# A change to a kernel

A Trainium2 kernel in Tile. Each change is traced through the code before it is run; then its result is given, and at the end why.

## The inputs

From the reference program:

~~~python
D_MODEL = 1024
BATCH = 1
SEQ = 1024
DEPTH = 1
EPS = 1e-6
POOL_WINDOWS = (2, 4, 8, 16)
N_POOL_GROUPS = len(POOL_WINDOWS)
POOL_WIDTH = D_MODEL // 2
POOL_GC = POOL_WIDTH // N_POOL_GROUPS
HEAD_DIM = 64
N_Q_HEADS = (D_MODEL // 2) // HEAD_DIM
N_KV_HEADS = 2
GROUP = N_Q_HEADS // N_KV_HEADS
ATTN_WIDTH = N_Q_HEADS * HEAD_DIM
KV_WIDTH = N_KV_HEADS * HEAD_DIM
WINDOW = 128
BLOCK = 128
NEG_INF = -1e30
ROPE_THETA = 500000.0
ROT_DIM = HEAD_DIM // 4
N_BRANCHES = 2
GATE_WIDTH = N_BRANCHES * D_MODEL
IN_SPLITS = (POOL_WIDTH, POOL_WIDTH + ATTN_WIDTH, POOL_WIDTH + ATTN_WIDTH + KV_WIDTH,
             POOL_WIDTH + ATTN_WIDTH + 2 * KV_WIDTH)
IN_WIDTH = POOL_WIDTH + ATTN_WIDTH + 2 * KV_WIDTH + GATE_WIDTH
D_FF = 4 * D_MODEL
kernel_name = "hybrid_pool_swa_sink_gated_block"
_drawn_inputs = setup_inputs
def setup_inputs(seed: int = 0) -> dict:
    key = jax.random.key(seed)
    ks = jax.random.split(key, 16)
    nrm = jax.random.normal
    f32 = jnp.float32
    def gain(k):
        return 1.0 + 0.1 * nrm(k, (DEPTH, D_MODEL), f32)
    return {
        "x": nrm(ks[0], (BATCH, SEQ, D_MODEL), f32),
        "g_mix_pre": gain(ks[1]),
        "w_in": nrm(ks[2], (DEPTH, D_MODEL, IN_WIDTH), f32) * D_MODEL ** -0.5,
        "b_in": 0.02 * nrm(ks[3], (DEPTH, IN_WIDTH), f32),
        "w_pool": nrm(ks[4], (DEPTH, N_POOL_GROUPS, POOL_GC, POOL_GC), f32) * POOL_GC ** -0.5,
        "pool_scale": 1.0 + 0.1 * nrm(ks[5], (DEPTH, POOL_WIDTH), f32),
        "attn_sinks": 0.5 * nrm(ks[6], (DEPTH, N_Q_HEADS), f32),
        "w_branch_pool": nrm(ks[7], (DEPTH, POOL_WIDTH, D_MODEL), f32) * POOL_WIDTH ** -0.5,
        "w_branch_attn": nrm(ks[8], (DEPTH, ATTN_WIDTH, D_MODEL), f32) * ATTN_WIDTH ** -0.5,
        "w_out": nrm(ks[9], (DEPTH, D_MODEL, D_MODEL), f32) * D_MODEL ** -0.5,
        "g_mix_post": gain(ks[10]),
        "g_mlp_pre": gain(ks[11]),
        "w_up": nrm(ks[12], (DEPTH, D_MODEL, D_FF), f32) * D_MODEL ** -0.5,
        "w_down": nrm(ks[13], (DEPTH, D_FF, D_MODEL), f32) * D_FF ** -0.5,
        "g_mlp_post": gain(ks[14]),
    }
def setup_inputs(seed=0):
    import zlib
    import numpy as np
    out = dict(_drawn_inputs(seed))
    spreads = {}
    factors = {'b_in': 3.3, 'attn_sinks': 8.0}
    for name, (base, spread) in spreads.items():
        noise = np.random.default_rng([zlib.crc32(name.encode()), seed]).standard_normal(out[name].shape)
        drawn = base * np.exp(spread * noise) if base else spread * noise
        out[name] = __import__('jax').numpy.asarray(drawn.astype(out[name].dtype))
    for name, factor in factors.items():
        out[name] = (out[name] * factor).astype(out[name].dtype)
    return out
~~~

## The kernel

This version passes the check below. Parts that the changes do not touch are left out, as marked.

~~~python
import numpy as np
from contextlib import ExitStack
import concourse.bass as bass
import concourse.tile as tile
from concourse import mybir
from concourse._compat import with_exitstack
F32 = mybir.dt.float32
F32R = mybir.dt.float32r
AF = mybir.ActivationFunctionType
ALU = mybir.AluOpType
AX = mybir.AxisListType
P = 128
S = 1024
D = 1024
NT = S // P
NK = D // P
EPS = 1e-6
NEG = -1e30
WINDOWS = (2, 4, 8, 16)
NH = 8
HD = 64
ROT = 16
THETA = 500000.0
F = 4096
NF = F // P
HEAD_ORDER = (0, 4, 1, 5, 2, 6, 3, 7)
PASSES = ((0, 0), (0, 1), (1, 0))
C_ID = 0
C_MASK = C_ID + P
C_COS = C_MASK + 2 * P
C_SIN = C_COS + NT * 8
C_CNT = C_SIN + NT * 8
C_N = C_CNT + 16
V_G = 0
V_BU = V_G + 8
V_BG = V_BU + 4
V_PS = V_BG + 16
V_ONE = V_PS + 4
V_N = V_ONE + 1
@with_exitstack
def block_kernel(ctx: ExitStack, tc, xt, x, consts, vecs, sinks, b_qkv, g_post, g_mlp, g_mlp_post,
# ... lines 42 to 44 left out
    cp = ctx.enter_context(tc.tile_pool(name="cp", bufs=1))
    bcp = ctx.enter_context(tc.tile_pool(name="bcp", bufs=2))
    st = ctx.enter_context(tc.tile_pool(name="st", bufs=3))
    wp = ctx.enter_context(tc.tile_pool(name="wp", bufs=6))
    sp = ctx.enter_context(tc.tile_pool(name="sp", bufs=3))
    psa_pool = tc.tile_pool(name="psa", bufs=1, space=bass.MemoryType.PSUM)
# ... lines 51 to 53 left out
    def nm(s):
        cnt[0] += 1
        return f"{s}_{cnt[0]}"
    def stage(shape):
        return st.tile([P] + shape, F32, tag="st", name=nm("st"))
    def wslot(shape):
        return wp.tile([P] + shape, F32R, tag="wh", name=nm("wh"))
    yp_pool = tc.tile_pool(name="yy", bufs=4, side="right")
    yy = yp_pool.__enter__()
    ga_ = ctx.enter_context(tc.tile_pool(name="ga", bufs=6))
    ap_pool = tc.tile_pool(name="ap", bufs=1)
    ap_ = ap_pool.__enter__()
    def at(tag, bufs, shape, dt=F32):
        return ap_.tile([P] + shape, dt, tag=tag, name=nm(tag), bufs=bufs)
    def bank(tag, shape=None):
        return psum["pool"].tile([P] + (shape or [512]), F32, tag=tag, name=nm(tag), bufs=psum["bufs"][tag])
    def small(n=8, tag="sm"):
        return sp.tile([P, n], F32, tag=tag, name=nm(tag))
    def flat(t):
        return t.rearrange("p a b -> p (a b)")
    def f32(ap):
        return ap.bitcast(F32)
    def split(hi, lo, src, eng=dve, first=None):
        if first is None:
            act.copy(hi, src)
        else:
            first.tensor_copy(hi, src)
        eng.tensor_tensor(lo, src, f32(hi), ALU.subtract)
# ... lines 82 to 84 left out
        ms = small()
# ... lines 86 to 96 left out
    ROOT_D = D ** -0.5
    def rsqrt_sum(out_r, a, b, n=1):
        s = small()
        ms = small()
        if n == 1:
            act.activation(s[:, :1], a, AF.Sqrt, bias=b)
            dve.tensor_tensor(ms[:, :1], a, b, ALU.add)
        else:
            dve.tensor_tensor(ms[:, :n], a, b, ALU.add)
            act.activation(s[:, :n], ms[:, :n], AF.Sqrt)
        r = small()
        dve.reciprocal(r[:, :n], s[:, :n])
        t = small()
        if n == 1:
            dve.scalar_tensor_tensor(t[:, :1], r[:, :1], r[:, :1], ms[:, :1], ALU.mult, ALU.mult)
        else:
            dve.tensor_tensor(t[:, :n], r[:, :n], r[:, :n], ALU.mult)
            dve.tensor_tensor(t[:, :n], t[:, :n], ms[:, :n], ALU.mult)
        dve.tensor_scalar(t[:, :n], t[:, :n], -0.5, 1.5, ALU.mult, ALU.add)
        dve.tensor_tensor(out_r, r[:, :n], t[:, :n], ALU.mult)
    cst = cp.tile([P, C_N], F32, name="cst")
    vec = cp.tile([P, V_N], F32, name="vec")
    snk = cp.tile([P, NH], F32, name="snk")
    nsnk = cp.tile([P, NH], F32, name="nsnk")
    r1 = cp.tile([P, NT], F32, name="r1")
    eps = cp.tile([P, 1], F32, name="eps")
    zeros = cp.tile([P, P], F32R, name="zeros")
# ... lines 124 to 127 left out
    pad = sp.tile([P, 32], F32, name="pad", bufs=1)
# ... lines 129 to 135 left out
    def bcast(src, n):
        t = bcp.tile([P, 1024], F32, tag="bc", name=nm("bc"))
        nc.sync.dma_start(t[:, :n], src.unsqueeze(0).broadcast_to([P, n]))
        return t
    xpool = tc.tile_pool(name="xp", bufs=16, side="right", reuse_waits="tile")
# ... lines 141 to 143 left out
    def mm_q(n, k, bq):
        for j, (xh, h) in enumerate(PASSES):
            pe.matmul(bq, xs_[k][n // 4][:, xh, n % 4 * P:(n % 4 + 1) * P], wq[k][:, h, :],
                      start=k == 0 and j == 0, stop=k == NK - 1 and j == 2)
    def bkv_of(n):
        return bkv[n // 2 * 2][:, n % 2, :] if n < 4 else bkv[n][:, 0, :]
    def mm_kv(n, k, joint=False):
        for j, (xh, h) in enumerate(PASSES):
            pe.matmul(bkv_of(n), xs_[k][n // 4][:, xh, n % 4 * P:(n % 4 + 1) * P],
                      wkv[k // 2][:, h, k % 2, :], start=k == 0 and j == 0 and not (joint and n % 2),
                      stop=k == NK - 1 and j == 2 and not (joint and n % 2 == 0))
# ... lines 155 to 158 left out
    for j in range(8):
        pe.matmul(bz, zeros, zeros.unsqueeze(1).broadcast_to([P, 4, P]), start=j == 0, stop=j == 7)
    def scaled(t, xs, gk, th, a, b):
        src = xs[:, th * 512 + a:th * 512 + b]
        act.activation(t[:, 0, a:b], src, AF.Identity, scale=gk)
        dve.scalar_tensor_tensor(t[:, 1, a:b], src, gk, f32(t[:, 0, a:b]), ALU.mult, ALU.subtract)
    later = []
    ssq = small()
    def square_row(n):
        t = at(*(("qkv", 3) if n % 2 == 0 else ("s4", 4)), [S])
        nc.sync.dma_start(t, x[n])
        act.activation(t, t, AF.Square, accum_out=ssq[:, n:n + 1])
    for k in range(NK):
        xs = at("s4", 4, [S])
# ... lines 173 to 189 left out
        halves_ = [xp.tile([P, 2, 512], F32R, tag="x", name=nm("x")) for _ in range(2)]
        gk = vec[:, V_G + k:V_G + k + 1]
        q = wslot([2, 512]) if k < 6 else ga_.tile([P, 2, 512], F32R, tag="ga", name=nm("wq"))
        if k % 2 == 0:
            wkv.append(ga_.tile([P, 2, 2, 256], F32R, tag="ga", name=nm("wkv")))
# ... lines 195 to 227 left out
    def tf_of(n):
        if n not in tfs:
            tfs[n] = flat(yy.tile([P, 2, 512], F32, tag="y", name=nm("tf"))) if n in (2, 3, 7) else at("qkv", 3, [1024])
        return tfs[n]
    def pre_q(n):
        dve.scalar_tensor_tensor(tf_of(n)[:, :512], bq[n], r1[:, n:n + 1], bq_b[:, :512], ALU.mult, ALU.add)
    def pre_kv(n):
        dve.scalar_tensor_tensor(tf_of(n)[:, 512:768], bkv_of(n), r1[:, n:n + 1], bq_b[:, 512:768], ALU.mult, ALU.add)
    def rotate(n):
# ... lines 237 to 242 left out
        b = sp.tile([P, 10, 2, 8], F32, tag="rb", name=nm("rb"), bufs=1)
# ... lines 244 to 249 left out
    def split_v(src, tag, bufs):
        t = at(tag, bufs, [6, HD], F32R)
        pool.memset(f32(t[:, ::5, :]), 0.0)
        split(t[:, 1::3, :], t[:, 2:4, :], src, pool, pool)
        return flat(t)
# ... lines 255 to 275 left out
    SCALE = HD ** -0.5
    def wide(ap):
        return ap.unsqueeze(1).unsqueeze(1).broadcast_to([P, 2, 2, P])
    def score_all(n):
        for g in range(2):
            score(n, g)
# ... lines 282 to 299 left out
    def score_prev(n, g):
        s4, other = prev.pop((n, g))
        dve.copy_predicated(s4, wide(from_prev), other)
    def softmax_max(n):
        s8 = scores[n].rearrange("p a b k -> p (a b) k")
        nmx, es, den = (sp.tile([P, NH], F32, tag=t, name=nm(t)) for t in ("nmx", "es", "den"))
        dve.tensor_reduce(nmx, s8, AX.X, ALU.max)
        dve.scalar_tensor_tensor(nmx, nmx, -SCALE, nsnk, ALU.mult, ALU.min)
        dve.tensor_tensor(es, snk, nmx, ALU.add)
        soft[n] = s8, nmx, es, den
    def softmax_exp(n, heads):
        s8, nmx, es, den = soft[n]
        if heads[0] == 0:
            act.activation(es, es, AF.Exp)
        for h in heads:
            act.activation(s8[:, h], s8[:, h], AF.Exp, scale=SCALE, bias=nmx[:, h:h + 1], accum_out=den[:, h:h + 1])
    def softmax_scale(n):
        s8, nmx, es, den = soft.pop(n)
        dve.tensor_tensor(den, den, es, ALU.add)
        dve.reciprocal(den, den)
        dve.tensor_tensor(s8, s8, den.unsqueeze(2).broadcast_to([P, NH, P]), ALU.mult)
    probs = {}
    def attend_t(n):
        s8 = scores.pop(n)
        pt = [at("s4", 4, [NH, P], F32R) for _ in range(2)]
        bs = bank("sc", [2, 4, P])
        for kv in range(2):
            for m in range(4):
                pe.transpose(bs[:, kv, m], s8[:, kv, m], ident)
        for kv in range(2):
            split(*(t[:, 4 * kv:4 * kv + 4] for t in pt), bs[:, kv])
        probs[n] = pt, None
    def attend_own(n):
        if n:
            pt = probs[n][0]
            pc = [at("s4", 4, [NH, P], F32R) for _ in range(2)]
            for t, s in zip(pc, pt):
                dve.tensor_tensor(t, f32(s), own_t.unsqueeze(1).broadcast_to([P, NH, P]), ALU.mult)
            probs[n] = pt, pc
    WINDOW = ((HD, 0), (3 * HD, 4 * HD))
    def attend_v(n):
        pt, pc = probs.pop(n)
        yt = yy.tile([P, 2, 512], F32, tag="y", name=nm("yt"))
# ... lines 343 to 352 left out
    rb = bcp.tile([P, 1024], F32, tag="bc", name="rb_all")
    def make_rb():
        row = z_dram[0][0]
        nc.sync.dma_start(row.rearrange("(n p) -> p n", p=P), r1)
        nc.sync.dma_start(rb, row.unsqueeze(0).broadcast_to([P, S]))
    def load_w(src, shape):
        ws = stage(shape)
        nc.sync.dma_start(ws, src)
        hi, lo = wslot(shape), wslot(shape)
        split(hi, lo, ws)
        return hi, lo
    def mm_fm(bs, whi, wlo, rhs, nk):
        for k in range(nk):
            for th in range(2):
                for hl in range(2):
                    pe.matmul(bs[th], whi[:, k, :], rhs(k, hl, th), start=k == 0 and hl == 0, stop=False)
            for th in range(2):
                pe.matmul(bs[th], wlo[:, k, :], rhs(k, 0, th), start=False, stop=k == nk - 1)
    def xr(k, hl, th):
        return xs_[k][th][:, hl, :]
    OPERAND = {1: "B11", 2: "B21", 3: "B22", 4: "T4", 5: "T1", 6: "T2", 7: "T3"}
    class Pairs:
        def __init__(self, src, big, result, close_first, close0, close1):
            self.src, self.big, self.result = src, big, result
            self.close_first, self.close0, self.close1 = close_first, close0, close1
            self.X = {n: [None] * 4 for n in OPERAND.values()}
            self.raw, self.w, self.sums, self.f0, self.b1 = {}, {}, {}, {}, {}
        def load(self, f, t=None):
            t = stage([NK, P]) if t is None else t
            nc.sync.dma_start(t, self.src[f])
            self.raw[f] = t
        def operand(self, p, i):
            r0, r1_ = self.raw[2 * p], self.raw.get(2 * p + 1)
            if i in (5, 6, 3):
                if p not in self.sums:
                    self.sums[p] = ga_.tile([P, 2, 4, P], F32, tag="ga", name=nm("ws"))
                    dve.tensor_tensor(self.sums[p][:, 0], r1_[:, :4], r1_[:, 4:], ALU.add)
                src, s2 = self.sums[p][:, 0], self.sums[p][:, 1]
                if i == 6:
                    dve.tensor_tensor(s2, src, r0[:, :4], ALU.subtract)
                    src = s2
                elif i == 3:
                    src = r0[:, 4:]
                    dve.tensor_tensor(src, src, s2, ALU.subtract)
            elif i == 7:
                src = r0[:, :4]
                dve.tensor_tensor(src, r0[:, :4], r1_[:, :4], ALU.subtract)
            else:
                src = r0[:, :4] if i == 1 else r0[:, 4:] if i == 2 else r1_[:, 4:]
            t = self.big([2, 4, P]) if i in (5, 6, 7) and p else wslot([2, 4, P])
            split(t[:, 0], t[:, 1], src)
            self.w[p, i] = t
        def prepare(self, p):
            self.load(2 * p)
            self.operand(p, 1)
            self.operand(p, 2)
        def mm(self, b, p, i, kts=range(4), after=False):
            w, xo = self.w[p, i], self.X[OPERAND[i]]
            for kt in kts:
                for j, (wh, xh) in enumerate(PASSES):
                    pe.matmul(b, w[:, wh, kt, :], xo[kt][:, xh, :], start=not after and kt == 0 and j == 0,
                              stop=kt == 3 and j == 2, skip_group_check=after)
        def m1(self, p, b, f=None):
            self.b1[p] = b
            self.mm(b, p, 1)
            self.f0[p] = self.result() if f is None else f
            act.copy(self.f0[p][:, 512:], b)
        def m2(self, p):
            b = self.b1.pop(p)
            self.mm(b, p, 2, after=True)
            self.close_first(self.f0[p][:, :512], b)
# ... lines 424 to 452 left out
    def flush(todo):
        while todo:
            todo.pop(0)()
    def ar(shape):
        return ga_.tile([P] + shape, F32R, tag="ga", name=nm("ar"))
    def load_u(gi):
        ws = stage([NK, P])
        nc.sync.dma_start(ws, w_u[gi])
        def parts():
            wu[gi] = wslot([NK, P]), wslot([NK, P])
            split(*wu[gi], ws)
        between[1].append(parts)
    def load_wb(gi):
        ws = stage([D])
        nc.sync.dma_start(ws, w_bp[gi])
        def parts():
            hi, lo = wb[gi] = wslot([D]), wslot([D])
            sc = vec[:, V_PS + gi:V_PS + gi + 1]
            act.activation(hi, ws, AF.Identity, scale=sc)
            dve.scalar_tensor_tensor(lo, ws, sc, f32(hi), ALU.mult, ALU.subtract)
        between[0].append(parts)
    def u_half(gi, th):
        if th == 0:
            ut[gi] = ga_.tile([P, S], F32, tag="ga", name=nm("u"))
# ... lines 477 to 491 left out
    def wb_mm(gi):
        whi, wlo = wb[gi]
        t = ga_.tile([P, D], F32, tag="ga", name=nm("wt"))
# ... lines 495 to 533 left out
    def fill(t):
        owed[0] += t
        while owed[0] > 0:
            c = next(stream, None)
            if c is None:
                owed[0] = 0.0
                return
            owed[0] -= c
    def pool_in(gi, u, place):
        w = WINDOWS[gi]
        act.activation(u, u, AF.Identity, bias=vec[:, V_BU + gi:V_BU + gi + 1])
        src, step = u, 1
        while step < w:
            t = place()
            dve.tensor_tensor(t[:, step:], src[:, step:], src[:, :S - step], ALU.add)
            dve.tensor_copy(t[:, :step], src[:, :step])
            src, step = t, 2 * step
        dve.scalar_tensor_tensor(u[:, w - 1:], src[:, w - 1:], 1.0 / w, u[:, w - 1:], ALU.mult, ALU.subtract)
        dve.tensor_tensor(src[:, :w - 1], src[:, :w - 1], cst[:, C_CNT:C_CNT + w - 1], ALU.mult)
        dve.tensor_tensor(u[:, :w - 1], src[:, :w - 1], u[:, :w - 1], ALU.subtract)
    def y_place():
        return flat(yy.tile([P, 2, 512], F32, tag="y", name=nm("t")))
    def gate_first(f, b):
        dve.tensor_tensor(f, b, rb[:, :512], ALU.mult)
    def gate_close(m, f):
        act.activation(f, f, AF.Sigmoid, bias=vec[:, V_BG + m:V_BG + m + 1])
        nc.scalar.dma_start(z_dram[m], f)
    def gate_close0(m, f):
        dve.tensor_tensor(f[:, 512:], f[:, 512:], rb[:, 512:], ALU.mult)
        gate_close(m, f)
    def gate_close1(m, f):
        dve.tensor_tensor(f, f, rb, ALU.mult)
        gate_close(m, f)
    def gate_result():
        return flat(yy.tile([P, 2, 512], F32, tag="y", name=nm("z")))
    gt = Pairs(w_g, ar, gate_result, gate_first, gate_close0, gate_close1)
    raw_x = {}
    def load_x(kt, place):
        for k in (kt, 4 + kt):
            t = place()
            nc.sync.dma_start(t, xt[k])
            raw_x.setdefault(kt, []).append(t)
# ... lines 576 to 590 left out
    for kt in range(4):
        for n, (k, th) in (("B11", (kt, 0)), ("B21", (4 + kt, 0)), ("B22", (4 + kt, 1))):
            gt.X[n][kt] = xs_[k][th]
    LOW, HIGH = range(4), range(4, 8)
    with tc.manual_schedule(engines={mybir.EngineType.PE, mybir.EngineType.DVE, mybir.EngineType.Activation}):
# ... lines 596 to 630 left out
        wpt = yy.tile([P, 2, 4, P], F32R, tag="y", name="wpt")
# ... lines 632 to 672 left out
        load_x(1, lambda: ga_.tile([P, S], F32, tag="ga", name=nm("xr")))
        for _ in build_gate(0, lambda: xp.tile([P, 2, 512], F32R, tag="x", name=nm("T"))):
# ... lines 675 to 677 left out
    psum["pool"] = ctx.enter_context(tc.tile_pool(name="ps", bufs=4, space=bass.MemoryType.PSUM,
                                                reuse_waits="tile"))
    psum["bufs"] = {"at": 4, "mm": 4}
    gp_pool = tc.tile_pool(name="gp", bufs=17, reuse_waits="tile")
    gp = gp_pool.__enter__()
    def g32(shape):
        return gp.tile([P] + shape, F32, tag="g", name=nm("g"))
    def gr(shape):
        return gp.tile([P] + shape, F32R, tag="g", name=nm("gr"))
    NG0, NHELD = 8, 6
    def first(p):
        gt.m1(p, bank("mm"), g32([S]) if 2 <= p < NHELD else None)
    def second(p):
        gt.m2(p)
        if p >= NHELD:
            nc.scalar.dma_start(z_dram[2 * p], gt.f0.pop(p))
    def later_builds():
        for kt in (1, 2, 3):
            yield from build_gate(kt, lambda: gr([2, 512]))
    with tc.manual_schedule(engines={mybir.EngineType.PE, mybir.EngineType.DVE, mybir.EngineType.Activation,
# ... lines 698 to 704 left out
        for p in range(NG0):
# ... lines 706 to 718 left out
            if p == 1:
                load_x(3, lambda: ga_.tile([P, S], F32, tag="ga", name=nm("xr")))
# ... lines 721 to 728 left out
    def load_attn():
        for kh in range(2):
            for th in range(2):
                ws, wl = stage([2, 512]), stage([2, 512])
                for kv in range(2):
                    src = y_dram[4 * kv + 2 * kh:4 * kv + 2 * kh + 2, :, th * 512:(th + 1) * 512]
# ... lines 735 to 738 left out
                hi = xp.tile([P, 2, 512], F32R, tag="x", name=nm("yahi"))
                lo = xp.tile([P, 2, 512], F32R, tag="x", name=nm("yalo"))
                split(hi, lo, ws)
                asp[th][kh] = (hi, lo)
    for p in range(8):
# ... lines 744 to 746 left out
        if p > 1:
            gt.load(2 * p)
            gt.load(2 * p + 1, g32([NK, P]) if p > 2 else None)
        for i in (6, 7, 5, 4, 3) if p else (5, 4, 3):
            gt.operand(p, i)
        tag = "at" if p % 2 == 0 else "mm"
        gt.rest(p, gate_result(), bank(tag), bank(tag), bank(tag), then=load_attn if p == 7 else None,
                b4=None if p else bank("mm"))
    def gate_load(m):
        t = g32([S])
        nc.sync.dma_start(t, z_dram[m])
        return t
    def branch(w, rhs, z):
        whi, wlo = load_w(w, [4, P])
        bs = [bank("mm"), bank("mm")]
        mm_fm(bs, whi, wlo, rhs, 4)
        for th in range(2):
            sl = slice(th * 512, (th + 1) * 512)
            dve.tensor_tensor(z[:, sl], z[:, sl], bs[th], ALU.mult)
        return z
    def pool_part(gi):
        u = yy.tile([P, S], F32, tag="y", name=nm("d"))
        nc.sync.dma_start(u, u_dram[gi])
        pool_in(gi, u, y_place)
        hi = xp.tile([P, S], F32R, tag="x", name=nm("yphi"))
        lo = xp.tile([P, S], F32R, tag="x", name=nm("yplo"))
        split(hi, lo, u)
        ysp[gi] = hi, lo
# ... lines 775 to 783 left out
    def parts(hi, lo):
        return hi, lo
    def flip(dst, src):
        act.activation(dst, src, AF.Identity, scale=-1.0)
    def split_half(tile_, src):
        t = tile_([2, 512])
        split(t[:, 0, :], t[:, 1, :], src)
        return t[:, 0, :], t[:, 1, :]
    def merged(m):
        zp = zm[m]
        first, second = zp[:, :512], zp[:, 512:]
        if m < 4:
            if m % 2 == 0:
                s3raw.append(ga_.tile([P, 2, 512], F32, tag="ga", name=nm("s3")))
# ... lines 798 to 806 left out
    def dma_sums(m):
        if 0 <= m - 6 < 4:
            nc.gpsimd.dma_start(zm[m - 2][:, :512], zm[m - 6][:, :512], accum_op=ALU.add)
        if 0 <= m - 5 < 4:
            nc.gpsimd.dma_start(zm[m - 5][:, :512], zm[m - 5][:, 512:], accum_op=ALU.add)
        if 0 <= m - 4 < 4:
            nc.gpsimd.dma_start(zm[m - 4][:, 512:], zm[m][:, 512:], accum_op=ALU.add)
    def wo_rows(c, h, j):
        return w_o[4 * h + 2 * c:4 * h + 2 * c + 2].rearrange("k p n -> p k n")[:, :, 512 * j:512 * j + 512]
    def wo_split(name, c, src, tile_):
        hi, lo = tile_(name + "h"), tile_(name + "l")
        split(hi, lo, flat(src))
        Wm.setdefault(name, [None] * 4)
        for i in range(2):
            Wm[name][2 * c + i] = hi[:, i * 512:(i + 1) * 512], lo[:, i * 512:(i + 1) * 512]
    def wo_raw(name, c, tile_):
        h, j = {"B11": (0, 0), "B12": (0, 1), "B21": (1, 0), "B22": (1, 1)}[name]
        t = tile_([2, 512])
        nc.sync.dma_start(t, wo_rows(c, h, j))
        return t
    def wo_add(t, name, c):
        h, j = {"B11": (0, 0), "B12": (0, 1), "B21": (1, 0), "B22": (1, 1)}[name]
        nc.gpsimd.dma_start(t, wo_rows(c, h, j), accum_op=ALU.add)
    def wo_early(name):
        return yy.tile([P, D], F32R, tag="y", name=nm(name))
    def wraw(shape):
        return wp.tile([P] + shape, F32, tag="wh", name=nm("qr"))
    nc.sync.dma_start(gm, g_mlp.rearrange("(k p) -> p k", p=P))
    gate_of, wraw_of, w_of, bs_of = {}, {}, {}, {}
    def bp_load(m):
        wraw_of[m] = stage([4, P])
        nc.sync.dma_start(wraw_of[m], wbp_dram[m])
    def bp_split(m):
        w_of[m] = wslot([4, P]), wslot([4, P])
        split(*w_of[m], wraw_of.pop(m))
    def bp_mul(m):
        zp = gate_of.pop(m)
        for th in range(2):
            sl = slice(th * 512, (th + 1) * 512)
            dve.tensor_tensor(zp[:, sl], zp[:, sl], bs_of[m][th], ALU.mult)
        dve.tensor_tensor(zp, zp, za[m], ALU.add)
        zm.append(zp)
    b11 = {}
    MANUAL = {mybir.EngineType.PE, mybir.EngineType.DVE, mybir.EngineType.Activation,
              mybir.EngineType.Pool}
    with tc.manual_schedule(engines=MANUAL):
        q1 = [wo_raw("B11", c, wraw) for c in range(2)]
        for c in range(2):
            wo_add(q1[c], "B12", c)
        bp_load(0)
        gate_of[0] = gate_load(0)
        bp_split(0)
        bp_load(1)
        for m in range(8):
# ... lines 861 to 873 left out
            if m in (4, 5):
                b11[m - 4] = wo_raw("B11", m - 4, stage)
            if m in (5, 6):
                wo_split("B11", m - 5, b11[m - 5], wo_early)
    xpool.__exit__(None, None, None)
    xqpool = tc.tile_pool(name="xq", bufs=4, side="right", reuse_waits="tile")
    xq = xqpool.__enter__()
    opool = tc.tile_pool(name="wo", bufs=12, side="right", reuse_waits="tile")
    wo = opool.__enter__()
    def wo_tile(name):
        return wo.tile([P, D], F32R, tag="wo", name=nm(name))
    gpost_b = bcast(g_post, D)
    junk_b = bcp.tile([P, D], F32, tag="bc", name="junk_b")
    b21 = [wo_raw("B21", c, stage) for c in range(2)]
    def mean_sq(src_halves, junk_halves):
        a = small(2, "sq")
        for i in range(2):
            act.activation(junk_halves[i], src_halves[i], AF.Square, scale=ROOT_D, accum_out=a[:, i:i + 1])
        b = small()[:, :1]
        dve.tensor_scalar(b, a[:, 0:1], EPS, None, ALU.add)
        r = small(1, "rr")
        rsqrt_sum(r, a[:, 1:2], b)
        return r
    def halves(t):
        return t[:, :512], t[:, 512:]
    hs = [None] * NT
    ct, sq2 = [None] * NT, [None] * NT
    def wo_mm(bs, a, w, after=False):
        for t in range(4):
            for k in range(4):
                for j, (ah, wh) in enumerate(PASSES):
                    pe.matmul(bs[t], Am[a][k][ah][:, t * P:(t + 1) * P], Wm[w][k][wh],
                              start=not after and k == 0 and j == 0, stop=k == 3 and j == 2, skip_group_check=after)
            yield t
    def out_sq(n, h):
        if sq2[n] is None:
            sq2[n] = sp.tile([P, 2], F32, tag=f"sq2_{n}", name=nm("sq2"), bufs=1)
        act.activation(junk_b[:, :512], ct[n][:, h * 512:(h + 1) * 512], AF.Square, scale=ROOT_D,
                       accum_out=sq2[n][:, h:h + 1])
    def out_post(n):
        t = ct[n]
        last = 1 if n < 4 else 0
        if n >= 4:
            xs = stage([D])
            nc.sync.dma_start(xs, x[n])
        b = small()[:, :1]
        dve.tensor_scalar(b, sq2[n][:, 1 - last:2 - last], EPS, None, ALU.add)
        r = small(1, "rr")
        rsqrt_sum(r, sq2[n][:, last:last + 1], b)
        dve.scalar_tensor_tensor(t, t, r, gpost_b, ALU.mult, ALU.mult)
        if n < 4:
            nc.gpsimd.dma_start(t, x[n], accum_op=ALU.add)
        else:
            dve.tensor_tensor(t, t, xs, ALU.add)
        nc.sync.dma_start(x1_dram[n], t)
    def out_norm(n):
        t = ct[n]
        r = mean_sq(halves(t), halves(junk_b))
        act.activation(t, t, AF.Identity, scale=r)
        hs[n] = t
    raw = [None] * 4
    def tr_block(th, k):
        b = bank("at", [4, P])
        for i in range(4):
            pe.transpose(b[:, i, :], hs[4 * th + i][:, k * P:(k + 1) * P], ident)
        return flat(b)
    def build_first(kt, h):
        if h == 0:
            raw[kt] = g32([2, 512])
        b = tr_block(0, 4 * h + kt)
        t = gr([2, 512])
        g = gm[:, 4 * h + kt:4 * h + kt + 1]
        act.activation(t[:, 0, :], b, AF.Identity, scale=g)
        dve.scalar_tensor_tensor(t[:, 1, :], b, g, f32(t[:, 0, :]), ALU.mult, ALU.subtract)
        act.activation(raw[kt][:, h, :], b, AF.Identity, scale=g)
        X["B21" if h else "B11"][kt] = t
    def tr_second(kt):
        return tr_block(1, kt), tr_block(1, 4 + kt)
    def build_second(kt, b12, b22):
        tmp = ga_.tile([P, 2, 512], F32, tag="ga", name=nm("tt"))
        r11, r21 = raw[kt][:, 0, :], raw[kt][:, 1, :]
        t3, t2 = tmp[:, 0, :], tmp[:, 1, :]
        g1, g2 = gm[:, kt:kt + 1], gm[:, 4 + kt:5 + kt]
        act.activation(t3, b12, AF.Identity, scale=g1)
        dve.scalar_tensor_tensor(r11, b12, g1, r11, ALU.mult, ALU.subtract)
        dve.scalar_tensor_tensor(t2, b22, g2, r11, ALU.mult, ALU.subtract)
        dve.scalar_tensor_tensor(t3, b22, g2, t3, ALU.mult, ALU.subtract)
        dve.tensor_tensor(r21, r21, t2, ALU.subtract)
        for name, src in (("T2", t2), ("T1", r11), ("T3", t3), ("B22", b22), ("T4", r21)):
            if name == "B22":
                t = ar([2, 512])
            else:
                t = (yy.tile([P, 2, 512], F32R, tag="y", name=nm(name)) if kt == 0 else
                     fp.tile([P, 2, 512], F32R, tag="T", name=nm(name)))
            if name == "B22":
                act.activation(t[:, 0, :], src, AF.Identity, scale=g2)
                dve.scalar_tensor_tensor(t[:, 1, :], src, g2, f32(t[:, 0, :]), ALU.mult, ALU.subtract)
            else:
                split(t[:, 0, :], t[:, 1, :], src)
            X[name][kt] = t
    def up_close_first(f, b):
        act.activation(f, b, AF.Relu)
    f_odd = {}
    def up_close0(m, f):
        act.activation(f[:, 512:], f[:, 512:], AF.Relu)
        act.activation(f, f, AF.Square)
        def store():
            g = f_odd.pop(m + 1)
            t = g32([2, 512])
            s4 = (g32([S]) if m < 2 * NF0 else bcp.tile([P, S], F32, tag="bc", name=nm("s4")))[:, :512]
# ... lines 984 to 994 left out
    def flush():
        while stores:
            stores.pop()()
    def up_close1(m, f):
        act.activation(f, f, AF.Relu)
        act.activation(f, f, AF.Square)
        f_odd[m] = f
        nc.scalar.dma_start(f_dram[m // 2][:, 2:4, :], f.rearrange("p (a b) -> p a b", b=512))
    def up_big(shape):
        return xq.tile([P] + shape, F32R, tag="x1", name=nm("wx"))
    up = Pairs(w_up, up_big, lambda: g32([S]), up_close_first, up_close0, up_close1)
    X = up.X
    with tc.manual_schedule(engines=MANUAL):
# ... lines 1008 to 1014 left out
        for t in wo_mm(bm, "A11", "B11"):
            if t == 0:
                wo_split("B21", 0, b21[0], wo_tile)
            elif t == 1:
                dma_sums(8)
                wo_split("B21", 1, b21[1], wo_tile)
            ct[4 + t] = xq.tile([P, D], F32, tag="x1", name=nm("c2"))
            act.copy(ct[4 + t][:, :512], bm[t])
        flip(gpost_b[:, 512:], gpost_b[:, 512:])
        def s12(k):
            hi, lo = gr([D]), gr([D])
            split(hi, lo, zm[k])
            Am["S2"][k] = hi[:, :512], lo[:, :512]
            Am["S1"][k] = hi[:, 512:], lo[:, 512:]
        b22 = [wo_raw("B22", c, stage) for c in range(2)]
        s12(0)
        s12(1)
        up.load(0)
        for t in wo_mm(bm, "A12", "B21", True):
            ct[t] = yy.tile([P, D], F32, tag="y", name=nm("c1"))
            act.copy(ct[t][:, :512], bm[t])
            if t < 2:
                wo_split("Q1", t, q1[t], wo_tile)
                wo_add(q1[t], "B22", t)
            else:
                s12(t)
            if t == 0:
                dma_sums(9)
        for c in range(2):
            wo_split("B22", c, b22[c], wo_tile)
        ba = [bank("at") for _ in range(4)]
        for t in wo_mm(ba, "S1", "Q1"):
            act.copy(ct[4 + t][:, 512:], ba[t])
            Am["A22"][t] = split_half(ar, zm[4 + t][:, 512:])
            if t < 2:
                wo_split("Q2", t, q1[t], wo_tile)
                wo_add(q1[t], "B21", t)
            else:
                for k in (2 * t - 4, 2 * t - 3):
                    Am["S4"][k] = split_half(gr, zm[4 + k][:, :512])
        up.operand(0, 1)
        up.operand(0, 2)
        up.load(2)
        bm = [bank("mm") for _ in range(4)]
        for t in wo_mm(bm, "S2", "Q2"):
            u = ct[4 + t]
            dve.tensor_tensor(u[:, :512], u[:, :512], bm[t], ALU.subtract)
            nc.gpsimd.dma_start(u[:, 512:], u[:, :512], accum_op=ALU.add)
            out_sq(t, 0)
            Am["S3"][t] = split_half(gr, s3raw[t // 2][:, t % 2, :])
            if t > 1:
                wo_split("Q3", t - 2, q3[t - 2], wo_tile)
        for t in wo_mm(ba, "S4", "B22", True):
            dve.tensor_tensor(ct[t][:, 512:], ct[4 + t][:, :512], ba[t], ALU.add)
            out_sq(t, 1)
            if t:
                out_post(t - 1)
            if t > 1:
                wo_split("Q4", t - 2, q1[t - 2], wo_tile)
        out_post(3)
        up.operand(1, 1)
        up.operand(1, 2)
        up.load(4)
        bm = [bank("mm") for _ in range(4)]
        for t in wo_mm(bm, "S3", "Q3"):
            out_norm(t)
            u = ct[4 + t]
            dve.tensor_tensor(u[:, 512:], u[:, 512:], bm[t], ALU.add)
            out_sq(4 + t, 1)
        up.operand(2, 1)
        up.operand(2, 2)
        up.load(6)
        for t in wo_mm(bm, "A22", "Q4", True):
            u = ct[4 + t]
            dve.tensor_tensor(u[:, :512], u[:, :512], bm[t], ALU.add)
            out_sq(4 + t, 0)
            if t:
                out_post(3 + t)
            if t > 1:
                out_norm(2 + t)
            build_first(t, 0)
            build_first(t, 1)
    opool.__exit__(None, None, None)
    fpool = tc.tile_pool(name="fp", bufs=12, side="right", reuse_waits="tile")
    fp = fpool.__enter__()
    NP = NF // 2
    NF0 = 7
    A_OF = {1: 0, 7: 1, 2: 2, 4: 3, 5: 4, 6: 5, 3: 6}
    B_OF = {"B11": (0, 0), "B12": (0, 1), "B21": (1, 0), "B22": (1, 1)}
    NS = NF // 4
# ... lines 1105 to 1107 left out
    def f_block(c, s_):
        return f_rows[s_, c]
    def w_block(name, s_):
        h, dj = B_OF[name]
        return w_rows[s_, h][:, :, dj * 512:(dj + 1) * 512]
    def m1_late(p):
        up.m1(p, bank("mm"), bcp.tile([P, S], F32, tag="bc", name=nm("f0")) if p < 6 else None)
    def first_kt(kt):
        up.mm(b6, 0, 6, (kt,))
        up.mm(b7, 0, 7, (kt,))
    with tc.manual_schedule(engines={mybir.EngineType.PE, mybir.EngineType.DVE, mybir.EngineType.Activation}):
        out_post(NT - 1)
        out_norm(NT - 2)
        up.load(8)
        up.load(10)
        up.m1(0, bank("mm"))
        up.operand(3, 1)
        up.m1(1, bank("mm"))
        up.operand(3, 2)
        out_norm(NT - 1)
        up.m1(2, bank("mm"))
        up.operand(4, 1)
        up.m1(3, bank("mm"))
        up.operand(4, 2)
        up.load(0)
        up.load(1)
        up.load(12)
        tr = tr_second(0)
        build_second(0, *tr)
        up.m2(0)
        up.operand(5, 1)
        tr = tr_second(1)
        up.m2(1)
        up.operand(5, 2)
        build_second(1, *tr)
        m1_late(4)
        tr = tr_second(2)
        up.m2(2)
        up.operand(0, 6)
        up.operand(0, 7)
        m1_late(5)
        tr3 = tr_second(3)
        up.m2(3)
        up.operand(6, 1)
        up.operand(6, 2)
        build_second(2, *tr)
        up.m2(4)
# ... lines 1155 to 1160 left out
        for i in (5, 4, 3):
            up.operand(0, i)
        for kt in range(1, 4):
            first_kt(kt)
    def load_pair(p):
        up.load(2 * p)
        up.load(2 * p + 1, g32([NK, P]))
    load_pair(1)
    up.rest(0, ga_.tile([P, S], F32, tag="ga", name="f1_first"), b6, b7, bank("at"), done=(6, 7),
            b4=bank("mm"))
    for p in range(1, NP):
        first = p < NF0
        for i in (6, 7, 5, 4, 3) if first else (1, 6, 2, 7, 5, 4, 3):
            up.operand(p, i)
        tag = "at" if p % 2 == 0 else "mm"
        if p == NP - 1:
            for s_, (ft, wt) in ((0, (stage([2, 512]), stage([2, 512]))), (1, (stage([2, 512]), g32([2, 512]))),
                                 (2, (g32([2, 512]), g32([2, 512])))):
                nc.sync.dma_start(ft, f_block(A_OF[1], s_))
# ... lines 1180 to 1188 left out
        if not first:
            up.m1(p, bank(tag))
        up.rest(p, g32([S]), bank(tag), bank(tag), bank(tag))
        stores.pop(0)()
    flush()
    gfin_b = bcast(g_mlp_post, D)
# ... lines 1195 to 1198 left out
    rpool = tc.tile_pool(name="rp", bufs=24, side="right", reuse_waits="tile")
    rp = rpool.__enter__()
    dl = ctx.enter_context(tc.tile_pool(name="dl", bufs=16, reuse_waits="tile"))
    def acc4(name):
        return [dl.tile([P, 512], F32, tag="acc", name=nm(name), bufs=16) for _ in range(4)]
    def raw_tile():
        return dl.tile([P, 2, 512], F32, tag="raw", name=nm("raw"), bufs=4)
    sq = sp.tile([P, 2, NT], F32, tag="fsq", name="fsq", bufs=1)
    rr = sp.tile([P, NT], F32, tag="frr", name="frr", bufs=1)
    junk = dl.tile([P, 512], F32, tag="junk", name="junk", bufs=1)
    res, xf = {}, {}
    def resident(name, s_):
        t = rp.tile([P, 2, 512], F32, tag="w", name=nm(name))
        nc.sync.dma_start(t, w_block(name, s_))
        res[name, s_] = t
    def streamed(name, s_):
        t = raw_tile()
        nc.sync.dma_start(t, w_block(name, s_))
        return t
    def operands(i, s_):
# ... lines 1219 to 1246 left out
        if i == PRODUCTS[-1] and s_ >= NS - 2:
            fo, wo_ = ([rp.tile([P, 2, 512], F32R, tag="w", name=nm("hold")) for _ in range(2)] for _ in range(2))
# ... lines 1249 to 1253 left out
        opers[i, s_] = fo, wo_
    def down_mm(i, s_, bs, after, order, last=(NS - 1, 1)):
        for s2, k2, t in order:
            fo, wo_ = opers[i, s2]
            for j, (fh, wh) in enumerate(PASSES):
                pe.matmul(bs[t], fo[fh][:, k2, t * P:(t + 1) * P], wo_[wh][:, k2, :],
                          start=not after and s2 == 0 and k2 == 0 and j == 0,
                          stop=(s2, k2) == last[:2] and j == 2, skip_group_check=after)
    def fin_sq(n, dj, v):
        act.activation(junk, v, AF.Square, scale=ROOT_D, accum_out=sq[:, dj, n:n + 1])
    def fin_gain(dj, o, v):
        dve.tensor_tensor(o, v, gfin_b[:, dj * 512:(dj + 1) * 512], ALU.mult)
    def fin_half(n, dj, v):
        fin_sq(n, dj, v)
        fin_gain(dj, v, v)
    def load_x1(n):
        t = rp.tile([P, 2, 512], F32, tag="w", name=nm("xf"))
        nc.sync.dma_start(flat(t), x1_dram[n])
        xf[n] = t
    def add_eps(ns, dj):
        dve.tensor_scalar(sq[:, dj, ns], sq[:, dj, ns], EPS, None, ALU.add)
    def fin_out(n, hv):
        if n not in xf:
            t = stage([2, 512])
            nc.sync.dma_start(flat(t), x1_dram[n])
            xf[n] = t
        for dj in (1, 0):
            o = xf[n][:, dj, :]
            dve.scalar_tensor_tensor(o, hv[dj][n % 4], rr[:, n:n + 1], o, ALU.mult, ALU.add)
            (nc.scalar if dj and n == NT - 1 else nc.sync).dma_start(out[n][:, dj * 512:(dj + 1) * 512], o)
    def last_tile(i, n, b, order):
        t = n - 4
        sums = small(2, "sq")
        b2 = bank("mm", [256])
        for h, o in ((0, b[:, :256]), (1, b2)):
            c = slice(h * 256, (h + 1) * 256)
            for s2, k2, _ in order:
                fo, wo_ = opers[i, s2]
# ... lines 1292 to 1296 left out
            else:
                dve.tensor_tensor(u[t][:, c], u[t][:, c], b2, ALU.add)
            act.activation(junk[:, c], u[t][:, c], AF.Square, scale=ROOT_D, accum_out=sums[:, h:h + 1])
        e = small()[:, :1]
        dve.tensor_tensor(e, sq[:, 1, n:n + 1], sums[:, 0:1], ALU.add)
        s, ms, r, t2 = (small()[:, :1] for _ in range(4))
        act.activation(s, sums[:, 1:2], AF.Sqrt, bias=e)
        dve.scalar_tensor_tensor(c11[t], u[t], -0.5, gfin_b[:, :512], ALU.mult, ALU.mult)
        dve.tensor_tensor(ms, sums[:, 1:2], e, ALU.add)
        dve.reciprocal(r, s)
        dve.scalar_tensor_tensor(t2, r, r, ms, ALU.mult, ALU.mult)
        dve.scalar_tensor_tensor(t2, t2, 3.0, r, ALU.subtract, ALU.mult)
# ... lines 1309 to 1313 left out
    PRODUCTS = (1, 5, 2, 3, 6, 7, 4)
    LATE = 3
    LATE_ORDER = ([(5, 0), (5, 1), (6, 0), (7, 0)], [(6, 1), (7, 1)], [(5, 2), (6, 2), (7, 2)],
# ... lines 1317 to 1320 left out
    AHEAD = 2
# ... lines 1322 to 1392 left out
    def fm(w, nm_):
        kk = w.shape[0] // P
        return c(w.reshape(kk, P, nm_, P).transpose(2, 1, 0, 3))
# ... lines 1396 to 1432 left out
def kernel(**inputs):
# ... lines 1434 to 1437 left out
    for name, arr in _layout(inputs):
        arrays[f"in_{name}_dram"] = np.ascontiguousarray(arr)
        args.append(nc.dram_tensor(f"in_{name}_dram", arr.shape, F32, kind="ExternalInput").ap())
    x1 = nc.dram_tensor("x1_dram", (NT, P, D), F32, kind="Internal").ap()
    spill = nc.dram_tensor("spill_dram", (28, P, S), F32, kind="Internal").ap()
    wbp = nc.dram_tensor("wbp_dram", (8, P, 4, P), F32, kind="Internal").ap()
    fd = nc.dram_tensor("f_dram", (NF // 2, P, 7, 512), F32, kind="Internal").ap()
    out = nc.dram_tensor("out_0_dram", (NT, P, D), F32, kind="ExternalOutput").ap()
# ... lines 1446 to 1450 left out
~~~

## The check

Each version is built for the chip and then run in the instruction-level simulator with its race detector on. The run must end, and the outputs must be finite and agree with the reference within bounds. A version can fail by a data race, a semaphore race, a deadlock, NaN or inf, wrong values, a read of memory that it has not written, or a refusal by the build. The simulator fills memory that was never written with NaN and refuses most reads of bytes that still belong to an earlier tile. Tile gives a tile its slot at its first write; tiles of one tag take their slots in the order in which the code first writes them, while other ready work may be reordered; a deadlock over slots is found when the kernel is built.

## Change 1, to the kernel above

~~~diff
--- before.py
+++ after.py
@@ -905,32 +905,48 @@
                     pe.matmul(bs[t], Am[a][k][ah][:, t * P:(t + 1) * P], Wm[w][k][wh],
                               start=not after and k == 0 and j == 0, stop=k == 3 and j == 2, skip_group_check=after)
             yield t
+    osq = sp.tile([P, 2, NT], F32, tag="osq", name="osq", bufs=1)
+    nsq = sp.tile([P, 2, NT], F32, tag="nsq", name="nsq", bufs=1)
+    orr = sp.tile([P, 4, NT], F32, tag="orr", name="orr", bufs=1)
     def out_sq(n, h):
-        if sq2[n] is None:
-            sq2[n] = sp.tile([P, 2], F32, tag=f"sq2_{n}", name=nm("sq2"), bufs=1)
         act.activation(junk_b[:, :512], ct[n][:, h * 512:(h + 1) * 512], AF.Square, scale=ROOT_D,
-                       accum_out=sq2[n][:, h:h + 1])
-    def out_post(n):
+                       accum_out=osq[:, h, n:n + 1])
+    def norm_sq(n):
+        act.activation(junk_b, ct[n], AF.Square, scale=ROOT_D, accum_out=nsq[:, 0, n:n + 1])
+    rooted = {}
+    def root(which, ns):
+        n = ns.stop - ns.start
+        s, ms = small()[:, :n], small()[:, :n]
+        if which == 0:
+            dve.scalar_tensor_tensor(ms, osq[:, 0, ns], EPS, osq[:, 1, ns], ALU.add, ALU.add)
+        else:
+            dve.tensor_scalar(ms, nsq[:, 0, ns], EPS, None, ALU.add)
+        act.activation(s, ms, AF.Sqrt)
+        rooted[which, ns.start] = s, ms
+    def invert(which, ns):
+        s, ms = rooted.pop((which, ns.start))
+        n = ns.stop - ns.start
+        r, t = small()[:, :n], small()[:, :n]
+        dve.reciprocal(r, s)
+        dve.tensor_tensor(t, r, r, ALU.mult)
+        dve.tensor_tensor(t, t, ms, ALU.mult)
+        dve.tensor_scalar(t, t, -0.5, 1.5, ALU.mult, ALU.add)
+        dve.tensor_tensor(orr[:, which, ns], r, t, ALU.mult)
+    xres = {}
+    def out_scale(n):
         t = ct[n]
-        last = 1 if n < 4 else 0
-        if n >= 4:
-            xs = stage([D])
-            nc.sync.dma_start(xs, x[n])
-        b = small()[:, :1]
-        dve.tensor_scalar(b, sq2[n][:, 1 - last:2 - last], EPS, None, ALU.add)
-        r = small(1, "rr")
-        rsqrt_sum(r, sq2[n][:, last:last + 1], b)
-        dve.scalar_tensor_tensor(t, t, r, gpost_b, ALU.mult, ALU.mult)
+        dve.scalar_tensor_tensor(t, t, orr[:, 0, n:n + 1], gpost_b, ALU.mult, ALU.mult)
         if n < 4:
             nc.gpsimd.dma_start(t, x[n], accum_op=ALU.add)
         else:
-            dve.tensor_tensor(t, t, xs, ALU.add)
+            dve.tensor_tensor(t, t, xres.pop(n), ALU.add)
         nc.sync.dma_start(x1_dram[n], t)
-    def out_norm(n):
-        t = ct[n]
-        r = mean_sq(halves(t), halves(junk_b))
-        act.activation(t, t, AF.Identity, scale=r)
-        hs[n] = t
+    def norm_scale(n):
+        act.activation(ct[n], ct[n], AF.Identity, scale=orr[:, 1, n:n + 1])
+        hs[n] = ct[n]
+    def load_res(n):
+        xres[n] = stage([D])
+        nc.sync.dma_start(xres[n], x[n])
     raw = [None] * 4
     def tr_block(th, k):
         b = bank("at", [4, P])
@@ -944,8 +960,8 @@
         t = gr([2, 512])
         g = gm[:, 4 * h + kt:4 * h + kt + 1]
         act.activation(t[:, 0, :], b, AF.Identity, scale=g)
+        act.activation(raw[kt][:, h, :], b, AF.Identity, scale=g)
         dve.scalar_tensor_tensor(t[:, 1, :], b, g, f32(t[:, 0, :]), ALU.mult, ALU.subtract)
-        act.activation(raw[kt][:, h, :], b, AF.Identity, scale=g)
         X["B21" if h else "B11"][kt] = t
     def tr_second(kt):
         return tr_block(1, kt), tr_block(1, 4 + kt)
@@ -1064,36 +1080,65 @@
             Am["S3"][t] = split_half(gr, s3raw[t // 2][:, t % 2, :])
             if t > 1:
                 wo_split("Q3", t - 2, q3[t - 2], wo_tile)
+        p01, p23, p45 = slice(0, 2), slice(2, 4), slice(4, 6)
         for t in wo_mm(ba, "S4", "B22", True):
             dve.tensor_tensor(ct[t][:, 512:], ct[4 + t][:, :512], ba[t], ALU.add)
             out_sq(t, 1)
-            if t:
-                out_post(t - 1)
-            if t > 1:
-                wo_split("Q4", t - 2, q1[t - 2], wo_tile)
-        out_post(3)
-        up.operand(1, 1)
-        up.operand(1, 2)
-        up.load(4)
+            if t < 2:
+                wo_split("Q4", t, q1[t], wo_tile)
+            if t == 2:
+                root(0, p01)
+            if t == 3:
+                invert(0, p01)
+                out_scale(0)
+                out_scale(1)
         bm = [bank("mm") for _ in range(4)]
         for t in wo_mm(bm, "S3", "Q3"):
-            out_norm(t)
+            if t == 0:
+                root(0, p23)
+            if t == 1:
+                invert(0, p23)
+                out_scale(2)
+                out_scale(3)
+                up.operand(1, 1)
+                up.operand(1, 2)
+            if t == 2:
+                norm_sq(0)
+                norm_sq(1)
+                root(1, p01)
+            if t == 3:
+                invert(1, p01)
+                norm_scale(0)
+                norm_scale(1)
             u = ct[4 + t]
             dve.tensor_tensor(u[:, 512:], u[:, 512:], bm[t], ALU.add)
             out_sq(4 + t, 1)
-        up.operand(2, 1)
-        up.operand(2, 2)
-        up.load(6)
+        load_res(4)
+        load_res(5)
         for t in wo_mm(bm, "A22", "Q4", True):
+            if t == 0:
+                norm_sq(2)
+                norm_sq(3)
+                root(1, p23)
+            if t == 1:
+                invert(1, p23)
+                norm_scale(2)
+                norm_scale(3)
+            if t == 2:
+                root(0, p45)
+                for kt in range(2):
+                    build_first(kt, 0)
+                invert(0, p45)
             u = ct[4 + t]
             dve.tensor_tensor(u[:, :512], u[:, :512], bm[t], ALU.add)
             out_sq(4 + t, 0)
-            if t:
-                out_post(3 + t)
-            if t > 1:
-                out_norm(2 + t)
-            build_first(t, 0)
-            build_first(t, 1)
+            if t == 2:
+                out_scale(4)
+                load_res(6)
+                out_scale(5)
+                load_res(7)
+        for kt in range(2, 4):
+            build_first(kt, 0)
     opool.__exit__(None, None, None)
     fpool = tc.tile_pool(name="fp", bufs=12, side="right", reuse_waits="tile")
     fp = fpool.__enter__()
@@ -1116,16 +1161,36 @@
         up.mm(b6, 0, 6, (kt,))
         up.mm(b7, 0, 7, (kt,))
     with tc.manual_schedule(engines={mybir.EngineType.PE, mybir.EngineType.DVE, mybir.EngineType.Activation}):
-        out_post(NT - 1)
-        out_norm(NT - 2)
+        p67 = slice(6, 8)
+        root(0, p67)
+        norm_sq(4)
+        norm_sq(5)
+        root(1, p45)
+        up.m1(0, bank("mm"))
+        invert(0, p67)
+        out_scale(6)
+        out_scale(7)
+        for kt in range(4):
+            build_first(kt, 1)
+        invert(1, p45)
+        norm_scale(4)
+        norm_scale(5)
+        up.m1(1, bank("mm"))
+        norm_sq(6)
+        norm_sq(7)
+        root(1, p67)
+        up.load(4)
+        up.operand(2, 1)
+        up.operand(2, 2)
+        up.load(6)
+        up.operand(3, 1)
+        invert(1, p67)
+        norm_scale(6)
+        norm_scale(7)
+        up.m1(2, bank("mm"))
+        up.operand(3, 2)
         up.load(8)
         up.load(10)
-        up.m1(0, bank("mm"))
-        up.operand(3, 1)
-        up.m1(1, bank("mm"))
-        up.operand(3, 2)
-        out_norm(NT - 1)
-        up.m1(2, bank("mm"))
         up.operand(4, 1)
         up.m1(3, bank("mm"))
         up.operand(4, 2)
~~~

### Trace

1. Hunks in order.
 - Hunk 1: drops the `sq2_n` tiles, `out_post` and `out_norm`. Adds to pool `sp` the one-buffer tiles `osq` and `nsq` `[P,2,8]` and `orr` `[P,4,8]`. Adds `norm_sq`, `root`, `invert`, `out_scale`, `norm_scale` and `load_res`. `root` and `invert` use `small()` (tag `sm`); `load_res` uses tag `st`.
 - Hunk 2: swaps an ACT and a DVE line in `build_first`.
 - Hunk 3: reorders the S4, S3 and A22 loops (tags `wo`, `wh`, `st`, `g`; banks `at`, `mm`).
 - Hunk 4: reorders the start of the following manual block and moves `build_first(kt, 1)` into it.

2. Hunk 1, values. `out_sq(n, h)` writes `osq[:, h, n]`. `root(0, ns)` forms `osq[:,0]+EPS+osq[:,1]`, and `invert` refines the reciprocal root with the `-0.5, 1.5` step, as `rsqrt_sum` does. The old sum was `sq2[last]` plus `sq2[1-last]+EPS`, the same terms. `norm_sq` scales by `ROOT_D` over all 1024 columns into `nsq[:,0,n]`, which equals the two halves of `mean_sq` summed. The operands are SBUF fp32 on DVE and ACT. `nsq[:,1]` and `orr[:,2:4]` are never read. Values agree.

3. Are all `osq` columns written before each `root(0, ...)`?
 - p01 at S4 t=2: half 0 comes from the S2 loop, half 1 from t=0 and t=1.
 - p23 at S3 t=0: half 1 comes from S4 t=2 and t=3.
 - p45 at A22 t=2: half 1 from S3 t=0 and t=1, half 0 from A22 t=0 and t=1.
 - p67 in the last block: A22 t=2 and t=3 finish it.
 Each writer stands above its reader, on tracked tiles.

4. Is `nsq` taken from the residual sum? `norm_sq(0)` at S3 t=2 follows `out_scale(0)` at S4 t=3, whose Pool DMA adds `x[0]` into `ct[0]`. `norm_sq(4)` follows `out_scale(4)` at A22 t=2. `norm_scale` overwrites `ct[n]` after the store to `x1_dram[n]` is issued; that is a tracked write-after-read on one tile, for which Tile generates the wait. `ct[4]`'s first half is read into `ct[0]` in the S4 loop, before `out_scale(4)` changes it. Closed.

5. Hunk 2: `raw[kt][:, h, :]` and `t[:,1,:]` are different tiles, and both lines only read bank `b`. Nothing crosses.

6. Hunk 3, `wo` (12 buffers). B21, Q1 and B22 take 4 each. Q2 takes B21's slots after `A12 x B21`, Q3 takes Q1's. Q4 is now split at S4 t=0 and t=1 while B22 (4) and Q3 (4) are live; Q2's four were last read by `wo_mm(bm, "S2", "Q2")`, which precedes the S4 loop. `q1[t]` received B21 from `wo_add(q1[t], "B21", t)` in the S1 loop, above. Fits.

7. Tag `st`, 3 buffers. Call the slots A, B, C: b22 pair A, B; load(0) C; load(2) A; res4 B; res5 C. res6 needs load(2) finished: `up.operand(1, 2)` stands in S3 t=1. res7 follows `out_scale(4)` and takes B. load(4) takes C after `out_scale(5)`. load(6) takes A after `out_scale(6)`, load(8) takes B after `out_scale(7)`, load(10) takes C after `up.operand(2, 2)`. None of these tiles is asked for while three older ones lack a reader above. Closed.

8. Tag `wh`, 6 buffers. Operands of pair 0 (2) and `q1` (2) are live when `up.operand(1, *)` takes 2 more. Pair 2 takes `q1`'s slots. `operand(3,1)` follows `m1(0)`, which frees `w[0,1]`; `operand(3,2)` follows `m1(2)`, with `w[1,1]` already free after `m1(1)`. Closed.

9. `build_first`: `up.m1(0)` needs B11 for all kt, set by kt 0 and 1 at A22 t=2 and kt 2 and 3 after the loop. B21 is complete before `up.m2(0)`. `hs[0..3]` exist after `norm_scale(3)` at A22 t=1. Tag `g`: 4 raw, 4 B11, 4 B21 and the results of `m1(0)` to `m1(3)` give 16 of 17, as in the old order. The `yy` tiles `ct[0..3]` are last transposed before `build_second(0, *tr)`. Closed.

10. Tag `sm`. `sp = ctx.enter_context(tc.tile_pool(name="sp", bufs=3))`, and `small` passes no `bufs`, so `sm` has 3 slots. One `root`/`invert` pair: `ms` and `s` are first written in `root`; `r` takes the third slot; `t` is written by `tensor_tensor(t, r, r)` after `reciprocal(r, s)`, the last read of `s`, so it takes the slot of `s`. Peak is 3. Does this hold when pairs are strung together? p01: root S4 t=2, invert t=3. p23 norm 0: root S3 t=0, invert t=1. p01 norm 1: root t=2, invert t=3. p23 norm 1: A22 t=0, t=1. p45 norm 0: both at t=2. None of these overlap.

11. Hunk 4 issues `root(0, p67)`, `norm_sq(4)`, `norm_sq(5)`, `root(1, p45)`, `up.m1(0, ...)`, then `invert(0, p67)`. Two roots are open together. Slots by first write:
 - `ms` of p67, by DVE `scalar_tensor_tensor`: slot 1.
 - `s` of p67, by ACT Sqrt: slot 2.
 - `ms` of p45, by DVE `tensor_scalar`: slot 3.
 - `s` of p45, by ACT Sqrt: a fourth, with none free.
 What frees one? `s` of p67 is last read by `dve.reciprocal(r, s)` in `invert(0, p67)`, and `ms` of p67 by the later `tensor_tensor(t, t, ms)`. `ms` of p45 is read by the waiting Sqrt itself and later by `invert(1, p45)`.

12. Could `reciprocal` run first and release slot 2? Its output `r` is itself an `sm` tile needing a slot, and it is first written after `s` of p45 in tag order. Even without that order all 3 slots are held by `ms`, `s`, `ms`. The block is a `manual_schedule` naming DVE and ACT, so `ms` of p45 cannot move behind `invert(0, p67)` on DVE. Earlier `sm` tiles can all be gone; the three holders belong to these two roots alone. The wait is a cycle: `s` of p45 needs a release, the release needs `reciprocal`, and `reciprocal` needs a slot for `r`.

13. Remaining: after `invert(0, p67)` the code has `invert(1, p45)` before `root(1, p67)`, so there is no second overlap. Banks: `m1(0)` takes `mm` and `build_first(kt, 1)` takes `at`, whose S4 readers are done. Space: `osq`, `nsq` and `orr` add 256 bytes per partition and the eight `sq2_n` tiles go away.

14. Weighing: values, written-before-read and the other tags close. The `sm` tag needs five live tiles (two `ms`, two `s` and `r`) against 3 slots on every order the manual block allows, and such a slot cycle is found when the kernel is built. The forecast is a deadlock at the second Sqrt of the last block. Left-out lines (`store`, `rest`) do not bear on these printed allocations.

Verdict before the run: it deadlocks (chance of passing: 4 in 100).

### Result

The version deadlocked.

~~~text
DeadlockException: Deadlock detected!
Tile st_753_4645 (needed by I-4646, InstDMACopy from kernel.py::382) is waiting for a slot of tag 'st' of pool 'st' (bufs=3); all of that tag's slots are held by st_720_4485, st_721_4490, st_750_4637.
Tile sm_730_4539 (needed by I-4542, InstActivation from kernel.py::924) is waiting for a slot of tag 'sm' of pool 'sp' (bufs=3); all of that tag's slots are held by sm_728_4533, sm_729_4534, sm_731_4540.
If the tiles on a line above must be live at the same time, raise bufs= for their tag or give some of them another tag.
  line 1511, in kernel: with tile.TileContext(nc) as tc:
~~~

## Trying a fix

Steps 11 and 12 found it: `sm_730_4539` is `s` of `root(1, p45)`; `sm_728_4533`, `sm_729_4534` and `sm_731_4540` are the three holders. The `st` line is downstream: `st_753_4645`, load(6), awaits `st_720_4485`, read by the blocked `out_scale(6)`. `invert(0, p67)` must precede `root(1, p45)`.

~~~diff
--- before.py
+++ after.py
@@ -1166,7 +1166,7 @@
         norm_sq(4)
         norm_sq(5)
-        root(1, p45)
         up.m1(0, bank("mm"))
         invert(0, p67)
+        root(1, p45)
         out_scale(6)
         out_scale(7)
~~~

Each `root` is now inverted before the next one opens, so `sm` peaks at three tiles, and no buffer or byte is added. `root(1, p45)` still follows both `norm_sq` calls and precedes its `invert`. With `out_scale(6)` free to run, load(6) gets its `st` slot. The `wh`, `g` and `y` counts close as before. The remaining risk is a fault in left-out lines or a later one that the deadlock hid. Chance of passing: 87 in 100.

The patched version passed the check.

The run confirms that moving `root(1, p45)` below `invert(0, p67)` clears both waits; the patched version was not run on a chip. It cures the fault and gives up the overlap of those two roots; on ACT the Sqrt of `root(1, p45)` now also stands behind the `act.copy` of `up.m1(0, ...)`. "`invert(0, p67)` must precede `root(1, p45)`" is too strong: a tag of their own for `s` and `ms` in `root` would also leave slots for `r` and `t`. No run tested any hunk alone.

## Why change 1 failed

A slot of a tag comes back only after its tile's last access, read or write. When all slots are held by tiles whose last readers cannot run until the waiting tile has its slot, the build stops, as the message reports. Here `reciprocal` in `invert(0, p67)` cannot run because its output `r` needs a slot of the same tag, after `s` of `root(1, p45)`. Before the change, `rsqrt_sum` took `s`, `ms`, `r` and `t` and read them for the last time within one call, so two calls never held scratch tiles open across each other.

On a chip. The build stops while the instructions are being ordered, so no program exists and nothing reaches a chip.

The trace in hindsight. Step 8 overcounts harmlessly: it calls `q1` live when `up.operand(1, *)` runs, but the last printed read of `q1`, the Q4 split at S4 t=0 and t=1, stands above that call. Steps 11 and 12 decided it. Step 10 rightly kept the earlier pairs apart, with a peak of 3. Step 7's order of the `st` tiles holds; the `st` wait is not a second fault, since the patched version leaves `load_res` and the loads as they were and passed.

To carry over. When a helper that opened and closed its scratch tiles in one call is split into two calls, count the tiles of that tag live wherever two first halves run before a second half, including the tiles the second half itself needs, against `bufs`.
